# A change to a kernel

A Trainium2 kernel in raw Bass. Each change is traced through the code before it is run; then its result is given, and at the end why.

## The inputs

From the reference program:

~~~python
D_MODEL = 1024
BATCH = 1
SEQ = 256
DEPTH = 1
MEM_LEN = 256
EPS = 1e-6
DA_HEADS = 4
DA_QK_DIM = 64
DA_V_DIM = 2 * DA_QK_DIM
DA_WIDTH = DA_HEADS * DA_V_DIM
QK_WIDTH = DA_HEADS * 2 * DA_QK_DIM
POOL_WINDOWS = (2, 4, 8, 16)
POOL_GROUPS = len(POOL_WINDOWS)
POOL_WIDTH = D_MODEL - DA_WIDTH
POOL_GROUP_DIM = POOL_WIDTH // POOL_GROUPS
MIX_WIDTH = DA_WIDTH + POOL_WIDTH
IN_WIDTH = 2 * QK_WIDTH + DA_WIDTH + POOL_WIDTH
ROPE_THETA = 500000.0
ROPE_DIM = DA_QK_DIM // 4
BLOCK_Q = 128
X_HEADS = 4
X_HEAD_DIM = D_MODEL // X_HEADS
D_FF = -(-(8 * D_MODEL) // (3 * 256)) * 256
DEPTH_2 = 2
CHUNK = 64
N_MEM = 256
HEAD_DIM = 64
MIX_WIDTH_2 = (D_MODEL * 3) // 4
N_MIX_HEADS = MIX_WIDTH_2 // HEAD_DIM
MEM_WIDTH = D_MODEL - MIX_WIDTH_2
N_MEM_HEADS = MEM_WIDTH // HEAD_DIM
D_FF_2 = 2816
DECAY_LORA = 64
AAA_LORA = 64
GATE_LORA = 128
Q_BLOCK = 128
N_MIXERS = 2
N_RWKV = (DEPTH_2 + 1) // 2
N_SB = DEPTH_2 // 2
ALPHA = (2 * DEPTH_2) ** 0.25
LN_EPS = 1e-5
def setup_inputs(seed=0):
    out = dict(first_inputs(seed))
    for name, value in second_inputs(seed + 1).items():
        if name != "x":
            out[name + "_2"] = value
    return out
def setup_inputs(seed=0):
    import zlib
    import numpy as np
    out = dict(_drawn_inputs(seed))
    spreads = {}
    factors = {'lambda_k1': 3.031,
     'lambda_q2': 3.196,
     'g_subln': 4.406,
     'g_mix_post': 3.342,
     'g_x_pre': 3.855,
     'g_mem': 2.754,
     'g_x_post': 4.129,
     'g_ffn_pre': 3.661,
     'g_ffn_post': 5.366,
     'rwkv_w_up_2': 8.0,
     'rwkv_k_k_2': 2.899,
     'rwkv_lnx_g_2': 8.0,
     'rwkv_lnx_b_2': 8.0}
    for name, (base, spread) in spreads.items():
        noise = np.random.default_rng([zlib.crc32(name.encode()), seed]).standard_normal(out[name].shape)
        drawn = base * np.exp(spread * noise) if base else spread * noise
        out[name] = __import__('jax').numpy.asarray(drawn.astype(out[name].dtype))
    for name, factor in factors.items():
        out[name] = (out[name] * factor).astype(out[name].dtype)
    return out
~~~

## The kernel

This version passes the check below. Parts that the changes do not touch are left out, as marked.

~~~python
import math
from contextlib import ExitStack
import numpy as np
import concourse.bass as bass
from concourse import mybir
F32 = mybir.dt.float32
F32R = mybir.dt.float32r
I32 = mybir.dt.int32
ALU = mybir.AluOpType
ACT = mybir.ActivationFunctionType
AX = mybir.AxisListType
P = 128
T = 256
D = 1024
FF = 2816
NF = FF // P
LAM0 = 0.8 - 0.6 * math.exp(0.0)
EPS = 1e-6
LN_EPS = 1e-5
LNX_EPS = 64e-5
ALPHA = 4.0 ** 0.25
C7 = 768
NEG = -3.0e38
DEC = -math.exp(-0.5)
NR, NH = 4, 6
TAIL = {"f1": 5, "wo0": 5, "f2": 5, "f3": 5, "wo1": 5, "f4": 5}
SPARE = {"f1": 3, "wo0": 2, "f2": 5, "f3": 5, "wo1": 2, "f4": 5}
tail_of = lambda layer: TAIL.get(layer, 3)
UW = 1024
TOP = 229312
K_ID, K_AM, K_SU, K_IU, K_M1, K_SL, K_LV = 0, 128, 512, 640, 768, 896, 1024
K_ONE, K_SEL2, K_FREQ, K_BO, K_SELH = 1408, 1536, 1538, 1546, 1674
NCST = K_SELH + C7
RW = [(2304, 256), (768, 512), (1280, 256), (0, 512), (512, 256), (1536, 512), (2048, 256), (2560, 256)]
LATE = [6, 7, 0, 1, 2, 3, 4, 5]
SB = [(1536, 512)] + [(n, 256) for n in (0, 768, 2304, 256, 1024, 512, 1280, 2048)]
POOLED = [4, 5, 6, 7, 0, 1, 2, 3]
DN = [[6, 7], [0, 1]]
NI = 18
VROWS = [("pool_scale", 4), ("g_subln", 1), ("rwkv_mu_2", 20), ("rwkv_w0_2", 6), ("rwkv_a0_2", 6),
         ("rwkv_k_k_2", 6), ("rwkv_k_a_2", 6), ("rwkv_r_k_2", 6), ("rwkv_lnx_g_2", 6), ("rwkv_lnx_b_2", 6)]
NV = sum(n for _, n in VROWS)
FILL = {1: [("pT", 0)], 2: [("pT", 1), ("two", 0)], 3: [("two", 1), ("pT", 2)], 4: [("pT", 3), ("two", 2)],
        5: [("two", 3), ("nb_t", 0)], 6: [("nb_t", 1), ("kh_t", 0)], 7: [("kh_t", 1), ("bv", 0)], 8: [("bv", 1), ("bv", 2)],
        15: [("x_start", 0)], 16: [("x_start", 1)]}
FILL.update({9 + i: [("gram_b", i // 2, i % 2)] for i in range(6)})
class Steps:
    def __init__(self, sem):
        self.sem, self.n, self.value, self.written = sem, 0, {}, False
    def new(self, *names):
        self.n += 1
        for name in names:
            assert self.value.setdefault(name, self.n) == self.n, name
        return self.sem
    def by(self, *name):
        return (self.sem, self.value[name]) if self.written else (self.sem, 1)
class Dry:
    def then_inc(self, sem, n):
# ... lines 59 to 61 left out
def cols(w, k0, nk, n0, n):
    return w[k0 * P:(k0 + nk) * P, n0:n0 + n].rearrange("(k p) n -> p k n", p=P)
def chunk(name, w, n0, n, nk=8):
    per = UW // n
    return [((name, n0), cols(w, k, per, n0, n), per, n) for k in range(0, nk, per)]
# ... lines 67 to 69 left out
def weight_units(I):
    plan = []
    for n in range(4):
        plan += chunk("w_in", I["w_in"], 512 * n, 512)
    for n in range(3):
        plan += chunk("w_xkv", I["w_xkv"], 512 * n, 512)
    rows = chunk("w_out", I["w_out"], 0, D)
    mkv = [chunk("mkv", I["w_mem_kv_2"], 256 * n, 256) for n in range(2)]
    plan += [rows[k] for k in POOLED] + chunk("w_xkv", I["w_xkv"], 1536, 512)
    for n in range(2):
        plan += chunk("w_xq", I["w_xq"], 512 * n, 512)
    plan += chunk("w_xo", I["w_xo"], 0, D)
    plan += mkv[0] + ffn_units("f0", I["w_gate"], I["w_up"], I["w_down"])
    plan += ffn_units("f1", I["ffn1_w_gate_2"][0], I["ffn1_w_up_2"][0], I["ffn1_w_down_2"][0]) + mkv[1]
    for n0, n in RW:
        plan += chunk("rw", I["rwkv_w_in_2"][0], n0, n)
    rows = chunk("wo0", I["w_out_2"][0], 0, D)
    plan += [rows[k] for k in LATE]
    plan += ffn_units("f2", I["ffn2_w_gate_2"][0], I["ffn2_w_up_2"][0], I["ffn2_w_down_2"][0])
    plan += ffn_units("f3", I["ffn1_w_gate_2"][1], I["ffn1_w_up_2"][1], I["ffn1_w_down_2"][1])
    for n0, n in SB:
        plan += chunk("sb", I["sb_w_in_2"][0], n0, n)
    rows = chunk("wo1", I["w_out_2"][1], 0, D)
    plan += [rows[k] for k in LATE]
    plan += ffn_units("f4", I["ffn2_w_gate_2"][1], I["ffn2_w_up_2"][1], I["ffn2_w_down_2"][1])
    return plan
def build_program(nc, I, cst_in, band_in, out):
    es = ExitStack()
    with es:
        sem = lambda n: es.enter_context(nc.semaphore(n))
        sb = lambda n, s, d=F32: es.enter_context(nc.sbuf_tensor(n, s, d))
        pe_done, act_done, dve_done, pool_done = (Steps(sem(n)) for n in ("pe_done", "act_done", "dve_done", "pool_done"))
        raw_in = [sem(f"raw_in{i}") for i in range(NR)]
        x_in = [sem(f"x_in{rb}") for rb in range(2)]
        gain_in = [sem(f"gain_in{g}") for g in range(2)]
        first_gain_in = sem("first_gain_in")
        id_in, tab_in, mem_in, vec_in, lam_sem, pos_in, band_sem, wpool_in, lora_in, x_out = (
            sem(n) for n in ("id_in", "tab_in", "mem_in", "vec_in", "lam_sem", "pos_in", "band_sem", "wpool_in",
# ... lines 108 to 122 stand in the diff
        junk = sb("junk", [P, D])
        st = sb("st", [P, 256])
        vrow = nc.alloc_sbuf_tensor_at("vrow", [P, P], F32, offset=nc.sbuf_base)
        mk2 = sb("mk2", [P, 2, T])
        mv2 = sb("mv2", [P, 2, T])
        pos_i = sb("pos_i", [P, 2], I32)
        mhalf = sb("mhalf", [P, 24])
        base = -(-nc.sbuf_base // 64) * 64
        def lay(offset, *specs):
            made = []
            for name, shape, *dtype in specs:
                made.append(nc.alloc_sbuf_tensor_at(name, shape, dtype[0] if dtype else F32, offset=offset))
                offset += -(-4 * math.prod(shape[1:]) // 64) * 64
            return (*made, offset)
        mh, ml, above = lay(base, ("mh", [P, 8, T], F32R), ("ml", [P, 8, T], F32R))
        kxT, vx, tmp, qkT, inner = lay(above, ("kxT", [P, 8, T]), ("vx", [P, 2, D]), ("tmp0", [P, 2, D]),
                                       ("qkT", [P, 8, T]))
        xn, v_sb, u_sb, band, wpool, lam_in, rope, pT, _ = lay(
            inner, ("xn", [P, 2, D]), ("v_sb", [P, 2, 512]), ("u_sb", [P, 2, 512]), ("band", [P, 8 * T]),
            ("wpool", [P, 4, P]), ("lam_in", [P, 4, 64]), ("rope", [P, 16 * 16]), ("aT", [P, 4, 3, P]))
        xn2, pbx, pTx, m2, _ = lay(inner, ("xn2", [P, 2, D]), ("pbx", [P, 4, 2, T]), ("pTx", [P, 2, 2, T]),
                                   ("m2", [P, 2, D]))
        qk, xqT = tmp, qkT
        ffn_tiles = []
        for f in range(5):
            hb, hh, hl, _ = lay(above if f < 2 else base, (f"fhb{f}", [P, 2, 2, 512]), (f"fhh{f}", [P, 4 * f + NF * T], F32R),
# ... lines 149 to 152 left out
        for f, k in SPARE.items():
            eh, el, _ = lay(TOP - 8 * UW * k, (f"{f}eh", [P, k, UW], F32R), (f"{f}el", [P, k, UW], F32R))
# ... lines 155 to 161 left out
        gc, _ = lay(at3, ("rgc", [P, 3840]))
# ... lines 163 to 194 left out
        byh, byl, qT, kT, smq, smo, vt, m3, m3n, sa, sw, spb, spT, _ = lay(
# ... lines 196 to 198 left out
        ident = cst[:, K_ID:K_ID + P]
        C = lambda k, n, p=P: cst[0:p, k:k + n]
        M_ = lambda k, n=P: C(k, n).bitcast(I32)
# ... lines 202 to 207 left out
        for name, n in VROWS:
            vplace[name] = r0
            r0 += n
        V = lambda name, i=0, n=1: vcol[:, vplace[name] + i:vplace[name] + i + n]
        VB = lambda name: V(name, 0, 6).unsqueeze(2).to_broadcast([P, 6, T])
        R = lambda k: rope[:, 16 * k:16 * k + 16]
        R3 = lambda k: R(k).rearrange("p (b f) -> p b f", b=2)
        nlam = st[:, 66:67]
        plan = weight_units(I)
        NU = len(plan)
        UNITS = {}
        for i, (key, *_) in enumerate(plan):
            UNITS.setdefault(key, []).append(i)
        last_of = lambda layer: UNITS[layer if layer in ("wo0", "wo1") else layer + "d", 0]
        spare_at = {last_of(f)[n - k]: (f, n) for f, k in SPARE.items() for n in range(k)}
        slot_of, former, holds, n_ring = [], [], {}, 0
        for i in range(NU):
            slot_of.append(spare_at.get(i, n_ring % NH))
            n_ring += i not in spare_at
            former.append(holds.get(slot_of[i]))
            holds[slot_of[i]] = i
        def after(name, n0, j=-1):
# ... lines 230 to 240 stand in the diff
        GAINS = [I["g_mix_pre"], I["g_mem"], I["g_mix_post"], I["g_x_pre"], I["g_x_post"], I["g_ffn_pre"], I["g_ffn_post"]]
        for i, j in ((0, 0), (0, 1), (0, 2), (1, 0), (1, 1), (1, 2)):
            GAINS += [I["ln_g_2"][i, j], I["ln_b_2"][i, j]]
        gain_at = lambda n: gb[:, n % 2, :]
        gain_by = lambda n: (gain_in[n % 2], 16 * (n // 2 + n % 2)) if n else (first_gain_in, 16)
        NORMS = {"f1": (7, 0.5, "rw"), "wo0": (9, 1.0, "g2"), "f2": (11, 0.5, "g3"), "f3": (13, 0.5, "sb"),
# ... lines 247 to 255 stand in the diff
        wide_q = lambda h, tb: [(xqT[:, 2 * h + j, rows[tb]], kxT[:, 2 * h + j, :]) for j in range(2)]
        half_q = lambda mq: (lambda h, tb: [(mq[64 * (h % 2):64 * (h % 2) + 64, h // 2, rows[tb]],
                                             mk2[64 * (h % 2):64 * (h % 2) + 64, h // 2, :])])
        wide_v = lambda h: [lambda mb, j=j: vx[:, mb, (2 * h + j) * P:(2 * h + j + 1) * P] for j in range(2)]
        half_v = lambda h: [lambda mb: mv2[:, mb, (h // 2) * P:(h // 2) * P + P]]
        MEMS = {"x": (256 ** -0.5, wide_q, wide_v, pbx, pTx, (4, 5), (4, 5), (2, 3)),
                "r": (0.125, half_q(mqT), half_v, rpb, rpT, (6, 7, 4, 5), (6, 7), (6, 7)),
                "s": (0.125, half_q(smq), half_v, spb, spT, (6, 7), (0, 1), (0, 1))}
        mem_st = lambda h, k: st[:, 128 + 8 * h + k:130 + 8 * h + k]
        KEYS = (slice(0, P), slice(P, 3 * P))
        pbuf = qk[:, 0:2, :].rearrange("p b d -> p (b d)")[:, 0:1536].rearrange("p (s m k) -> p s m k", s=2, m=2)
        sc8 = 64 ** -0.5
        da_banks = lambda h: (4, 5) if h % 2 == 0 else (6, 7)
        da_st = lambda h, k, i, m=0, n=2: st[:, 72 + 16 * (h % 2) + 4 * k + 2 * i + m:72 + 16 * (h % 2) + 4 * k + 2 * i + m + n]
        pooled_T = xn[:, :, :].rearrange("p b d -> p (b d)")[:, 0:1024].rearrange("p (g t) -> p g t", g=4)
        bandv = band[:, :].rearrange("p (s g t) -> p s g t", s=2, g=4)
        dan = u_sb
        H = lambda h, ck: (slice(64 * (h % 2), 64 * (h % 2) + 64), h // 2, rows[ck])
        cut_ = lambda a, bl, w: a.rearrange("p (n two b) -> p n two b", two=2, b=bl)[:, :, w, :]
        NB = (4, 2)
        heads = lambda q: range(8 * q, 8 * q + 2 * NB[q])
        hcol = lambda h: slice(64 * (h % 8), 64 * (h % 8) + 64)
# ... lines 278 to 285 left out
        RW_OF = {n0 // P + 2 * q: n0 for n0, n in RW for q in range(n // T)}
# ... lines 287 to 289 left out
        def sync_program(sp):
            def load(i):
                _, src, nk, _ = plan[i]
# ... lines 293 to 308 left out
        def pool_program(pool):
# ... lines 310 to 357 left out
            row_power("g0", 0)
            sum_power("xo", 1)
            row_power("g0", 1)
# ... lines 361 to 363 left out
            gain(7, *dve_done.by("xn", "g0", 1))
# ... lines 365 to 406 left out
            for o, k in ((0, K_SU), (P, K_ONE), (2 * P, K_SU)):
                pool.tensor_copy(m3[:, o:o + P], C(k, P)).then_inc(pool_done.new(("m3", o)), 1)
# ... lines 409 to 436 left out
        def act_program(act):
            split = [0]
            def hi_to(n):
                for i in range(split[0], min(n, NU)):
                    act.wait_ge(raw_in[i % NR], 16 * (i // NR + 1))
                    if former[i] is not None:
                        act.wait_ge(*pe_done.by("used", former[i]))
                    elif i == UNITS["wo0", 0][6]:
# ... lines 445 to 453 left out
            def turn(name, rb):
                _, hi, _, banks = TURNS[name]
                for g in range(2):
                    act.wait_ge(*pe_done.by("turned", name, rb, g))
                    copy(hi[:, 4 * g:4 * g + 4, rows[rb]], four(banks[rb][g]), "T", name, rb, g)
# ... lines 459 to 473 left out
            def evict(name, n0, banks, dst, *label):
                for rb in range(2):
                    act.wait_ge(*pe_done.by("ps", name, n0, rb))
                    copy(dst(rb), ps[banks[rb]][:, 0:dst(rb).free_size()], *label, rb)
            def one(key, h):
                scale, _, _, pb, _, banks, *_ = MEMS[key]
                act.wait_ge(*dve_done.by("nm", key, h))
                for tb in range(2):
                    fn(pb[:, h, tb, :], pair(banks[h % len(banks)])[:, tb, :], ACT.Exp, "e", key, h, tb, scale=scale,
                       bias=mem_st(h, 2)[:, tb:tb + 1], accum_out=mem_st(h, 4)[:, tb:tb + 1])
            def turned_p(key, h):
                _, _, _, _, pT_, _, banks, _ = MEMS[key]
                act.wait_ge(*pe_done.by("pT", key, h))
                copy(pT_[:, h % 2, :, :], pair(banks[h % len(banks)]), "pT", key, h)
            def two(key, h):
                bank = MEMS[key][7][h % len(MEMS[key][7])]
                act.wait_ge(*pe_done.by("two", key, h))
                if key == "x":
                    copy(xh[:, 2 * h:2 * h + 2, :], pair(bank), "two", key, h)
# ... lines 493 to 495 left out
            def ffn(f, last):
                hb, hh, _ = ffn_tiles[f]
# ... lines 498 to 561 left out
            def mixed(q):
# ... lines 563 to 565 left out
                for k in range(2):
                    copy(xh[:, 4 + 2 * q + k, :], ps[6 + q][:, hf[k]], "mixed", q, k, scale=V("pool_scale", 2 * q + k))
# ... lines 568 to 570 left out
            def keys_of(c, banks):
                act.wait_ge(*pe_done.by("ps", "w_xkv", 512 * c))
                for q in range(2):
                    copy(kxT[:, 4 * c + 2 * q:4 * c + 2 * q + 2, :], pair(banks[q]), "kx", c, q)
# ... lines 575 to 605 left out
            for q in range(2):
                act.wait_ge(*pe_done.by("danT", q))
                copy(xh[:, 2 * q:2 * q + 2, :], pair(4 + q), "danT", q, scale=V("g_subln"))
# ... lines 609 to 621 left out
            def queries_of(c, banks):
                act.wait_ge(*pe_done.by("ps", "w_xq", 512 * c))
                for q in range(2):
                    copy(xqT[:, 4 * c + 2 * q:4 * c + 2 * q + 2, :], pair(banks[q]), "xq", c, q)
# ... lines 626 to 653 left out
            square_row("g0", 0, x[:, 0, :], "sq", "xo", 0, 1)
            more()
            act.wait_ge(*act_done.by("sq", "g0", 0))
            square_sum("xo", 1)
            turn("g0", 0)
# ... lines 659 to 661 left out
            square_row("g0", 1, x[:, 1, :], "sq", "xo", 1, 1)
            more()
            turn("g0", 1)
            ffn(0, -4)
            act.wait_ge(*act_done.by("sq", "g0", 1))
# ... lines 667 to 761 left out
            def turned(name, q, bank, n, dst):
# ... lines 763 to 770 left out
            for q in range(2):
                turned("v_t0", q, q, NB[q], Vtm[:, 0, :])
            for q in range(2):
                turned("v_t1", q, 2 + q, NB[q], Vtm[:, 1, :])
            for i in range(NI + 2):
# ... lines 776 to 785 left out
                for name, *to in FILL.get(i, ()):
# ... lines 787 to 790 left out
                    elif name == "nb_t":
                        turned("nb_t", *to, 6 + to[0], NB[to[0]], nbT)
                    elif name == "kh_t":
                        turned("kh_t", *to, 6 + to[0], NB[to[0]], khT)
# ... lines 795 to 803 left out
            hi_to(UNITS["wo0", 0][6])
# ... lines 805 to 819 left out
            hi_to(UNITS["wo0", 0][7] + 1)
# ... lines 821 to 839 left out
            def q_in(n0, bank):
                act.wait_ge(*pe_done.by("ps", "sb", n0))
                copy(qT[:, n0 // P:n0 // P + 2, :], pair(bank), "qT", n0 // T, scale=0.125)
            def k_in(n0, bank):
                act.wait_ge(*pe_done.by("ps", "sb", n0))
                copy(kT[:, n0 // P - 6:n0 // P - 4, :], pair(bank), "kT", n0 // T - 3)
# ... lines 846 to 916 left out
            hi_to(UNITS["wo1", 0][6] + 1)
# ... lines 918 to 920 left out
            hi_to(UNITS["wo1", 0][6] + 2)
            O(2)
            L(7)
            hi_to(UNITS["wo1", 0][6] + 3)
# ... lines 925 to 927 left out
            hi_to(UNITS["wo1", 0][6] + 4)
# ... lines 929 to 931 left out
            hi_to(UNITS["wo1", 0][6] + 5)
# ... lines 933 to 941 left out
        def dve_program(dve):
# ... lines 943 to 961 left out
            def turn_half(name, rb, g):
                _, hi, lo, banks = TURNS[name]
                dve.wait_ge(*act_done.by("T", name, rb, g))
                lower(lo[:, 4 * g:4 * g + 4, rows[rb]], four(banks[rb][g]), hi[:, 4 * g:4 * g + 4, rows[rb]], "T", name, rb, g)
# ... lines 966 to 1062 left out
            def one(key, h):
                scale_, _, _, pb, _, banks, *_ = MEMS[key]
                dve.wait_ge(*pe_done.by("one", key, h))
                reduce(mem_st(h, 0), pair(banks[h % len(banks)]), ALU.max, "mx", key, h)
# ... lines 1067 to 1075 left out
            def two_x(h):
                dve.wait_ge(*act_done.by("two", "x", h))
                lower(xl[:, 2 * h:2 * h + 2, :], pair((2, 3)[h % 2]), xh[:, 2 * h:2 * h + 2, :], "two", "x", h)
# ... lines 1079 to 1104 left out
            tt(R3(0), st[:, 68:70].unsqueeze(2).to_broadcast([P, 2, 8]), C(K_FREQ, 8).unsqueeze(1).to_broadcast([P, 2, 8]),
# ... lines 1106 to 1128 left out
            for rb in range(2):
                v = qk[:, rb, :].rearrange("p (h d) -> p h d", d=64)
                t1, t2 = v[:, :, 0:8], v[:, :, 8:16]
                cs, sn = (z[:, rb, :].unsqueeze(1).to_broadcast([P, 16, 8]) for z in (R3(2), R3(3)))
# ... lines 1133 to 1144 left out
            def maxima(h):
                s = h % 2
                for m in range(2):
                    dve.wait_ge(*pe_done.by("sc", h, m))
                    tt(pbuf[:, s, m, :], ps[da_banks(h)[m]][:, 0:384], C(K_AM, 384), ALU.add, "masked", h, m)
# ... lines 1150 to 1154 left out
            def weights(h):
# ... lines 1156 to 1160 left out
                tt(o2, o2, nlam.to_broadcast([P, 2]), ALU.mult, "sc_lam", h)
# ... lines 1162 to 1171 left out
            for q in range(2):
                dve.wait_ge(*act_done.by("mixed", q, 1))
                for k in range(2):
                    g = 2 * q + k
                    stt(xl[:, 4 + g, :], ps[6 + q][:, hf[k]], V("pool_scale", g), xh[:, 4 + g, :].bitcast(F32),
# ... lines 1177 to 1187 left out
            for i in range(2):
# ... lines 1189 to 1194 left out
                tt(dan[:, i, :].rearrange("p (h d) -> p h d", h=4), ps[4 + i][:, :].rearrange("p (h d) -> p h d", h=4),
                   st[:, 112 + 4 * i:116 + 4 * i].unsqueeze(2).to_broadcast([P, 4, P]), ALU.mult, "dan", i)
            lo_to(after("w_out", 0, 2))
            for q in range(2):
                dve.wait_ge(*act_done.by("danT", q))
                stt(xl[:, 2 * q:2 * q + 2, :], pair(4 + q), V("g_subln"), xh[:, 2 * q:2 * q + 2, :].bitcast(F32),
# ... lines 1201 to 1209 left out
            row_norm("q", 0, x, 3, xn2)
            add("mix", 1, tmp)
            row_mean("q", 1)
            row_norm("q", 1, x, 3, xn2)
# ... lines 1214 to 1240 left out
            row_mean("g0", 0)
            row_norm("g0", 0, x, 5, xn2)
            sum_mean("xo", 1)
            scale("xo", 1, 4, tmp)
            turn("g0", 0)
            add("xo", 1, tmp)
            more()
            row_mean("g0", 1)
            row_norm("g0", 1, x, 5, xn2)
            more()
            turn("g0", 1)
# ... lines 1252 to 1267 left out
            def scan(q):
                for k in range(2):
                    c = 2 * q + k
                    dve.wait_ge(*act_done.by("ld", c))
                    for n in range(2):
                        dve.tensor_tensor_scan(w1[:, c, rows[n]], C(K_ONE, P), LD[:, c, rows[n]], 0.0, ALU.mult,
# ... lines 1274 to 1291 left out
            tt(decay[:, :, 1:P + 1], twelve(w1), twelve(w1)[:, :, 63:64].to_broadcast([P, 12, P]), ALU.subtract, "lr")
# ... lines 1293 to 1321 left out
            z_in(2)
            def gram_a(g):
                for par in range(2):
                    dve.wait_ge(*pe_done.by("gram", g, par))
                    tt(AP[:, 8 * g + par:8 * g + 8:2, :], four((4, 6, 4)[g] + par),
                       C(K_SL, P).unsqueeze(1).to_broadcast([P, 4, P]), ALU.mult, "gram", g, par)
            def substitute(j):
                n, m = 15 - j, j + 1
                of = product[:, 0:2 * n * m].rearrange("p (s i c) -> p s i c", s=2, c=m)
                below = in_halves(inverse, 32 * m, [32, n], [1, m])
                if j:
                    dve.wait_ge(*dve_done.by("inverse", j - 1))
                tt(of, in_halves(by_tile, 33 * j + 1, [1, n], [0, m]), in_halves(inverse, 32 * j, [0, n], [1, m]),
                   ALU.mult, "product", j)
                dve.wait_ge(*dve_done.by("product", j))
                tt(below, below, of, ALU.add, "inverse", j)
            def one_x(h):
                _, _, _, _, _, banks, *_ = MEMS["r"]
                dve.wait_ge(*pe_done.by("one", "r", h))
                reduce(mem_st(h, 0), pair(banks[h]), ALU.max, "mx", "r", h)
                dve.wait_ge(*dve_done.by("mx", "r", h))
                ts(mem_st(h, 2), mem_st(h, 0), -0.125, None, ALU.mult, ALU.bypass, "nm", "r", h)
            def inv_a(i):
                lv, g = level(i)
                dve.wait_ge(*pe_done.by("q", i))
                tt(Qm[i % 3], ps[2 + i % 2][:, 0:256].rearrange("p (k t) -> p k t", k=4),
                   C(K_LV + 64 * lv, 64).unsqueeze(1).to_broadcast([P, 4, 64]), ALU.mult, "qm", i)
            def inv_b(i):
                lv, g = level(i)
                bl = 2 << lv
                xo = cut_(XIg(g).rearrange("p m t -> p (m t)"), bl, 1)
                dve.wait_ge(*pe_done.by("inv", i))
                tt(xo, xo, ps[4 + i % 2][:, 0:256].rearrange("p (n b) -> p n b", b=bl), ALU.add, "xi", i)
            def gram_b(ck, g, par, b0):
                of = lambda a, p: a[:, 4 * g + p:4 * g + p + 3:2, :]
                dve.wait_ge(*pe_done.by("ga", ck, g, par))
                dve.wait_ge(*(pool_done.by("bm1", g) if ck else pool_done.by("mr0")))
                dve.copy_predicated(of(BM[ck], par), M_(K_SU, 2 * P).unsqueeze(1).to_broadcast([P, 2, 2 * P]),
                                    pair(b0)).then_inc(dve_done.new(("bm", ck, g, par)), 1)
                dve.wait_ge(*pe_done.by("gb", ck, g, par))
                dve.copy_predicated(of(MR[ck], 1 - par), M_(K_IU).unsqueeze(1).to_broadcast([P, 2, P]),
                                    ps[b0 + 1][:, 0:T].rearrange("p (k t) -> p k t", k=2)).then_inc(dve_done.new(("mr", ck, g, par)), 1)
            def z_of(q):
                dve.wait_ge(*pe_done.by("zst", q))
                for k in range(NB[q]):
                    c = 4 * q + k
                    stt(Z0[:, c, :], ps[4 + q][:, k * P:k * P + P], zsc[:, c:c + 1], C(K_BO, P), ALU.mult, ALU.mult, "z0s", c)
            gram_a(0)
            gram_a(1)
            lo_to(after("rw", 512, 1))
            z_in(4)
            gram_a(2)
            lo_to(after("rw", 1536, 0))
# ... lines 1375 to 1437 left out
            lo_to(UNITS["wo0", 0][6])
            for ck in range(2):
                S = lambda k, q: st[:, 144 + 12 * k + 8 * q:144 + 12 * k + 8 * q + 2 * NB[q]]
                each = lambda a, q: a.unsqueeze(2).to_broadcast([P, 2 * NB[q], 64])
# ... lines 1442 to 1459 left out
            for q in range(3):
# ... lines 1461 to 1470 left out
                if q == 0:
                    lo_to(UNITS["wo0", 0][7] + 1)
# ... lines 1473 to 1530 left out
            lo_to(UNITS["wo1", 0][6] + 1)
# ... lines 1532 to 1534 left out
            lo_to(UNITS["wo1", 0][6] + 2)
            O(2)
            L(7)
            lo_to(UNITS["wo1", 0][6] + 3)
# ... lines 1539 to 1541 left out
            lo_to(UNITS["wo1", 0][6] + 4)
# ... lines 1543 to 1545 left out
            lo_to(UNITS["wo1", 0][6] + 5)
            O(5)
            ln_add("wo1")
            ffn(4, -1)
            ln_add("f4")
        def pe_program(pe):
            def mm(o, l, r, start, stop):
                return pe.matmul(o, l, r, start=start, stop=stop, skip_group_check=True)
            def three(o, lh, ll, rh, rl, start, stop):
                mm(o, lh, rh, start, False)
                mm(o, lh, rl, False, False)
                return mm(o, ll, rh, False, stop)
            def x_half(name, n0, j, rb, hi, lo, banks, turned=None):
                i = UNITS[name, n0][j]
                nk, n, h, l = unit(i)
                if rb == 0:
                    pe.wait_ge(*dve_done.by("lo", i))
                for k in range(nk):
                    kt = j * nk + k
                    if turned and kt % 4 == 0:
                        pe.wait_ge(*dve_done.by("T", turned, rb, kt // 4))
                    last = three(ps[banks[rb]][:, 0:n], hi[:, kt, rows[rb]], lo[:, kt, rows[rb]], h[:, k, :], l[:, k, :],
                                 kt == 0, kt == 7)
                came = [("ps", name, n0, rb)] if kt == 7 else []
                if rb:
                    came.append(("used", i))
# ... lines 1572 to 1584 stand in the diff
                    x_half(name, n0, j, 1, hi, lo, banks)
                    yield j
            def w_chunk(name, n0, hi, lo, banks, turned=None):
                kt = 0
                for j, i in enumerate(UNITS[name, n0]):
                    nk, n, h, l = unit(i)
                    pe.wait_ge(*dve_done.by("lo", i))
                    for k in range(nk):
                        if turned and kt % 4 == 0:
                            pe.wait_ge(*dve_done.by("T", turned, 1, kt // 4))
                        for c in range(n // P):
                            o, s = ps[banks[c // 2]][:, hf[c % 2]], slice(c * P, c * P + P)
                            mm(o, h[:, k, s], xh_of(hi, kt), kt == 0 and c % 2 == 0, False)
                            mm(o, h[:, k, s], xh_of(lo, kt), False, False)
                            last = mm(o, l[:, k, s], xh_of(hi, kt), False, kt == 7)
                        kt += 1
                    last.then_inc(pe_done.new(("used", i), *([("ps", name, n0)] if kt == 8 else [])), 1)
                    yield j
            xh_of = lambda a, kt: a[:, kt, :]
            def through(chunk_):
                for _ in chunk_:
                    pass
            def down(name, layer, hi, lo, order):
                units, tail = UNITS[name, 0], tail_of(layer)
                def part(n, rb):
                    _, _, h, l = unit(units[n])
# ... lines 1611 to 1630 left out
            def turn_half(name, rb, g):
                src, _, _, banks = TURNS[name]
                for k in range(4):
                    c = 4 * g + k
                    last = pe.transpose(ps[banks[rb][g]][:, k * P:k * P + P], src[:, rb, c * P:c * P + P], ident)
                last.then_inc(pe_done.new(("turned", name, rb, g)), 1)
# ... lines 1637 to 1653 left out
            def one(key, h):
                _, pairs, _, _, _, banks, *_ = MEMS[key]
                for tb in range(2):
                    ab = pairs(h, tb)
                    for j, (l, r) in enumerate(ab):
                        last = mm(pair(banks[h % len(banks)])[:, tb, :], l, r, j == 0, j == len(ab) - 1)
                last.then_inc(pe_done.new(("one", key, h)), 1)
            def ones(key, h0):
                _, pairs, _, _, _, banks, *_ = MEMS[key]
                for tb in range(2):
                    for h in (h0, h0 + 1):
                        (l, r), = pairs(h, tb)
                        last = mm(pair(banks[h % len(banks)])[:, tb, :], l, r, True, True)
                        if tb:
                            last.then_inc(pe_done.new(("one", key, h)), 1)
            def turned_p(key, h):
                _, _, _, pb, _, _, banks, _ = MEMS[key]
                pe.wait_ge(*dve_done.by("p", key, h, 1))
                for mb in range(2):
                    for tb in range(2):
                        last = pe.transpose(ps[banks[h % len(banks)]][:, mb * T + tb * P:mb * T + tb * P + P],
                                            pb[:, h, tb, mb * P:mb * P + P], ident)
                last.then_inc(pe_done.new(("pT", key, h)), 1)
            def two(key, h):
                _, _, tiles, _, pT_, _, _, banks = MEMS[key]
                pe.wait_ge(*act_done.by("pT", key, h))
                for j, tile in enumerate(tiles(h)):
                    for mb in range(2):
                        last = mm(ps[banks[h % len(banks)]][:, hf[j]], tile(mb), pT_[:, h % 2, mb, :], mb == 0, mb == 1)
                last.then_inc(pe_done.new(("two", key, h)), 1)
            def ffn(f, turned, rest, layer):
                hb, hh, hl = ffn_tiles[f]
                lead = 4 if layer in SPARE else 3
# ... lines 1687 to 1697 stand in the diff
                            turn_rows(hb[:, 0, :, :], 2 * q, 4 + q, "back", f, q)
# ... lines 1699 to 1705 stand in the diff
                        pe.wait_ge(*dve_done.by("hlo", f, n // 4, n % 4 // 2))
            of_x = lambda kt: xh[:, kt, :], lambda kt: xl[:, kt, :]
            pe.wait_ge(id_in, 16)
            pe.wait_ge(*dve_done.by("xn", "in", 0))
            turn("in", 0)
            x_lead("w_in", 0, (0, 1), "in")
            pe.wait_ge(*dve_done.by("xn", "in", 1))
            turn("in", 1)
            x_rest("w_in", 0, (0, 1), "in")
            for j in x_chunk("w_in", 512, xh, xl, (2, 3)):
                if j == 1:
                    pe.wait_ge(vec_in, 16 * len(VROWS))
                    pe.transpose(ps[6][:, 0:NV], vrow[0:NV, :], cst[0:NV, 0:NV]).then_inc(pe_done.new(("vrow",)), 1)
            pe.wait_ge(*act_done.by("qk", 0, 1))
            for j in x_chunk("w_in", 1024, xh, xl, (0, 1)):
                if j == 1:
                    pe.wait_ge(*dve_done.by("xn", "mem", 0))
                    pe.wait_ge(*act_done.by("vcol"))
                    turn("mem", 0)
                elif j == 2:
                    pe.wait_ge(*dve_done.by("xn", "mem", 1))
                    turn("mem", 1)
            pe.wait_ge(*act_done.by("qk", 1, 1))
            for j in x_chunk("w_in", 1536, xh, xl, (2, 3)):
# ... lines 1730 to 1757 left out
            for j in w_chunk("w_xkv", 0, mh, ml, (0, 1)):
# ... lines 1759 to 1772 left out
            for j in w_chunk("w_xkv", 512, mh, ml, (2, 3)):
# ... lines 1774 to 1786 left out
            for j in x_chunk("w_xkv", 1024, mh, ml, (0, 1)):
# ... lines 1788 to 1811 left out
            for j in range(3):
                x_half("w_xkv", 1536, j, 0, mh, ml, (2, 3))
                x_half("w_xkv", 1536, j, 1, mh, ml, (2, 3))
            pe.wait_ge(*dve_done.by("xn", "q", 0))
            turn("q", 0)
            x_half("w_xkv", 1536, 3, 0, mh, ml, (2, 3))
            pe.wait_ge(*dve_done.by("xn", "q", 1))
            turn("q", 1)
            x_half("w_xkv", 1536, 3, 1, mh, ml, (2, 3))
            pe.wait_ge(*dve_done.by("T", "q", 1, 1))
            through(w_chunk("w_xq", 0, xh, xl, (0, 1)))
            pe.wait_ge(*act_done.by("vx", 1, 1))
            for j in w_chunk("w_xq", 512, xh, xl, (2, 3)):
# ... lines 1825 to 1854 left out
            through(w_chunk("mkv", 0, mh, ml, (2,)))
            pe.wait_ge(*dve_done.by("xn", "g0", 0))
            turn("g0", 0)
# ... lines 1858 to 1861 left out
            ffn(0, "g0", turn_g0, None)
            turn_added("g1", "f0", 0)
            ffn(1, "g1", turn_added, "f0")
            for j in range(2):
                x_half("mkv", 256, j, 0, mh, ml, (2, 3))
                x_half("mkv", 256, j, 1, mh, ml, (2, 3))
# ... lines 1868 to 1876 left out
            def f_unit(q):
                for k in range(2):
                    last = mm(ps[(4, 6, 7)[q]][:, hf[k]], C(K_SELH + (2 * q + k) * P, P, 12), iT[:, :], True, True)
                last.then_inc(pe_done.new(("unit", q)), 1)
            through(w_chunk("rw", 2304, xh, xl, (0,), "rw"))
            pe.wait_ge(*act_done.by("mv2", 1))
            for j in w_chunk("rw", 768, xh, xl, (2, 3)):
# ... lines 1884 to 1890 left out
            for j in w_chunk("rw", 1280, xh, xl, (0,)):
# ... lines 1892 to 1902 left out
            for j in w_chunk("rw", 0, xh, xl, (2, 3)):
                if j == 2:
                    pe.wait_ge(*act_done.by("kk2"))
                    for tb in range(2):
                        for c in range(6):
                            last = mm(ps[4][:, 12 * tb + 2 * c:12 * tb + 2 * c + 2], LD[:, c, rows[tb]], C(K_SEL2, 2), True, True)
# ... lines 1909 to 1914 left out
            for j in w_chunk("rw", 512, xh, xl, (0,)):
# ... lines 1916 to 1926 left out
            for j in w_chunk("rw", 1536, xh, xl, (2, 3)):
# ... lines 1928 to 1931 left out
            through(w_chunk("rw", 2048, xh, xl, (0,)))
            pe.wait_ge(*act_done.by("z", 12))
            through(w_chunk("rw", 2560, xh, xl, (2,)))
            def inv_a(i):
                lv, g = level(i)
# ... lines 1937 to 1942 left out
                pe.wait_ge(*(dve_done.by("qm", i - 2) if i >= 2 else act_done.by("v_t1", i)))
                for k in range(4):
                    last = mm(bQ[:, 64 * k:64 * k + 64], AP[:, 4 * g + k, :], cut_(XI[:, 4 * g + k, :], 2 << lv, 1), True, True)
                last.then_inc(pe_done.new(("q", i)), 1)
            def inv_b(i):
# ... lines 1948 to 1950 left out
                pe.wait_ge(*dve_done.by("qm", i))
# ... lines 1952 to 2001 left out
            for i in range(NI + 2):
# ... lines 2003 to 2006 left out
                for name, *to in FILL.get(i, ()):
# ... lines 2008 to 2023 left out
                    elif name == "bv":
# ... lines 2025 to 2030 left out
                        mm(ps[6 + q % 2][:, :], C(K_BO, P), BV[:, 2 * q:2 * q + 2, :], True, True).then_inc(pe_done.new(("bo", q)), 1)
# ... lines 2032 to 2051 left out
            pe.wait_ge(*dve_done.by("qm", NI - 1))
# ... lines 2053 to 2122 left out
            def L(h):
                b, s = ps[6 + h % 2 if h < FIRST else 2], sa[:, h % NS, :]
                tri, ones = C(K_SL, P), C(K_ONE, P)
# ... lines 2126 to 2138 left out
            through(w_chunk("sb", 0, xh, xl, (2,)))
            through(w_chunk("sb", 768, xh, xl, (3,)))
            pe.wait_ge(*act_done.by("vt", 0, 1))
            through(w_chunk("sb", 2304, xh, xl, (0,)))
            S(0)
            for j in w_chunk("sb", 256, xh, xl, (1,)):
                if j == 1:
                    S(1)
            for j in w_chunk("sb", 1024, xh, xl, (2,)):
# ... lines 2148 to 2150 left out
            for j in w_chunk("sb", 512, xh, xl, (3,)):
# ... lines 2152 to 2157 left out
            for j in w_chunk("sb", 1280, xh, xl, (0,)):
# ... lines 2159 to 2164 left out
            for j in x_chunk("sb", 2048, xh, xl, (1, 2)):
# ... lines 2166 to 2211 left out
                    pe.wait_ge(*dve_done.by("later", 10))
                    L(11)
                elif n == 6:
                    O(5)
                if n >= 2:
                    pe.wait_ge(*dve_done.by("O", n - 2, 1))
            ffn(4, "g4", turn_normed, "wo1")
        act_program(Dry())
        dve_program(Dry())
        pool_program(Dry())
        pe_program(Dry())
        for steps in (pe_done, act_done, dve_done, pool_done):
            steps.n, steps.written = 0, True
        sync_program(nc.sync)
        pool_program(nc.gpsimd)
        act_program(nc.scalar)
        dve_program(nc.vector)
        pe_program(nc.tensor)
def constants():
    c = np.zeros((P, NCST), np.float32)
    i, j = np.arange(P)[:, None], np.arange(P)[None, :]
    c[:, K_ID:K_ID + P] = i == j
    c[:, K_AM:K_AM + P] = c[:, K_AM + 2 * P:K_AM + 3 * P] = np.where(j > i, np.float32(NEG), np.float32(0))
    c[:, K_SU:K_SU + P] = i < j
    c[:, K_IU:K_IU + P] = i <= j
    c[:, K_M1:K_M1 + P] = (j == i + 1) & (i % 2 == 0)
    c[:, K_SL:K_SL + P] = i > j
    for lv in range(6):
        b = 2 << lv
        odd = (np.arange(64) // b) * 2 * b + b + np.arange(64) % b
        row = np.arange(P)[:, None]
        c[:, K_LV + 64 * lv:K_LV + 64 * lv + 64] = (row // (2 * b) == odd[None, :] // (2 * b)) & (row // b % 2 == 0)
    c[:, K_ONE:K_ONE + P] = 1
    c[:, K_SEL2:K_SEL2 + 2] = i // 64 == np.arange(2)[None, :]
    c[:, K_FREQ:K_FREQ + 8] = np.float32(500000.0) ** (-np.arange(0, 16, 2, dtype=np.float32) / np.float32(16))
    c[:, K_BO:K_BO + P] = i // 64 == j // 64
    f = np.arange(C7)[None, :]
    c[0:12, K_SELH:K_SELH + C7] = np.arange(12)[:, None] == f // 64
    s = np.arange(T)[:, None, None]
    w = np.array([2, 4, 8, 16])[None, :, None]
    t = np.arange(T)[None, None, :]
    band = np.where((s <= t) & (s > t - w), np.float32(1) / np.minimum(t + 1, w).astype(np.float32), np.float32(0))
    band = (band - (s == t)).astype(np.float32)
    band = band.reshape(2, P, 4, T).transpose(1, 0, 2, 3).reshape(P, 8 * T)
    return c, np.ascontiguousarray(band)
NAMES = [
    "x", "mem", "positions", "g_mix_pre", "w_in", "lambda_q1", "lambda_k1", "lambda_q2", "lambda_k2", "g_subln",
    "w_pool", "pool_scale", "w_out", "g_mix_post", "g_x_pre", "g_mem", "w_xq", "w_xkv", "w_xo", "g_x_post",
    "g_ffn_pre", "w_gate", "w_up", "w_down", "g_ffn_post", "mem_2", "ffn1_w_gate_2", "ffn1_w_up_2",
    "ffn1_w_down_2", "ffn2_w_gate_2", "ffn2_w_up_2", "ffn2_w_down_2", "ln_g_2", "ln_b_2", "w_out_2",
    "w_mem_kv_2", "rwkv_w_in_2", "rwkv_mu_2", "rwkv_w0_2", "rwkv_w_up_2", "rwkv_a0_2", "rwkv_a_up_2",
    "rwkv_g_up_2", "rwkv_k_k_2", "rwkv_k_a_2", "rwkv_r_k_2", "rwkv_lnx_g_2", "rwkv_lnx_b_2", "sb_w_in_2",
]
def kernel(**inputs):
# ... lines 2266 to 2281 left out
~~~

## The check

Each version is built for the chip and then run in the instruction-level simulator with its race detector on. The run must end, and the outputs must be finite and agree with the reference within bounds. A version can fail by a data race, a semaphore race, a deadlock, NaN or inf, wrong values, a read of memory that it has not written, or a refusal by the build. The simulator fills memory that was never written with NaN and refuses most reads of bytes that still belong to an earlier tile.

## Change 1, to the kernel above

~~~diff
--- before.py
+++ after.py
@@ -108,15 +108,19 @@
                              "lora_in", "x_out"))
         ps = [es.enter_context(nc.psum_tensor(f"ps{i}", [P, 512], F32)) for i in range(8)]
         raw = sb("raw", [P, NR, UW])
-        wh = sb("wh", [P, NH, UW + 4], F32R)[:, :, 0:UW]
-        wl = sb("wl", [P, NH, UW + 4], F32R)[:, :, 0:UW]
+        wh = sb("wh", [P, NH, UW + 16], F32R)
+        wl = sb("wl", [P, NH, UW + 16], F32R)
         x = sb("xres", [P, 2, D])
         gb = sb("gb", [P, 2, D])
         at = nc.sbuf_base
         sb("odd", [P, 8])
         at += 32
-        xh = sb("xh", [P, 8, T + 4], F32R)[:, :, 0:T]
-        xl = sb("xl", [P, 8, T + 4], F32R)[:, :, 0:T]
+        xh_all = sb("xh", [P, 8 * T + 32], F32R)
+        xl_all = sb("xl", [P, 8 * T + 32], F32R)
+        rows_at = lambda a, o: a[:, o:o + 8 * T].rearrange("p (k t) -> p k t", t=T)
+        xh, xl = rows_at(xh_all, 0), rows_at(xl_all, 0)
+        x_off = [(24, 24), (28, 28), (8, 8), (24, 8), (0, 0)]
+        xhs, xls = [rows_at(xh_all, a) for a, _ in x_off], [rows_at(xl_all, b) for _, b in x_off]
         xf = nc.alloc_sbuf_tensor_at("xf", [P, 2, 2048], F32, offset=at)
         cst = sb("cst", [P, NCST])
         vcol = sb("vcol", [P, NV])
@@ -230,11 +234,20 @@
             turn_of = lambda i: i - NH if i in spare_at else former[i]
             return next((i for i in range(NH, NU) if turn_of(i) > UNITS[name, n0][j]), NU)
         after_first = lambda layer: after(layer if layer in ("wo0", "wo1") else layer + "d", 0, -tail_of(layer))
+        def unit_at(i):
+            name, n0 = plan[i][0]
+            if name[0] != "f":
+                return 0, 0
+            if name[2] == "d":
+                return ((0, 0), (4, 4), (8, 8), (16, 16), (0, 8))[min(4, (i - UNITS[plan[i][0]][0]) // 4)]
+            by = ((0, 0), (8, 8), (0, 8), (16, 16), (0, 16), (4, 4))
+            return ((0, 0), (8, 8), (4, 4), (16, 16), (8, 0), (0, 8))[n0 // 512] if name[2] == "g" else by[n0 // 512]
         def slot(tiles, i):
             if i in spare_at:
                 f, n = spare_at[i]
                 return spare[f][tiles][:, n, :]
-            return (wh, wl)[tiles][:, slot_of[i], :]
+            o = unit_at(i)[tiles]
+            return (wh, wl)[tiles][:, slot_of[i], o:o + UW]
         def unit(i):
             _, _, nk, n = plan[i]
             return nk, n, *(slot(t, i).rearrange("p (k n) -> p k n", k=nk) for t in range(2))
@@ -247,9 +260,10 @@
                  "wo1": (15, 1.0, "g4"), "f4": (17, 0.5, None)}
         TURNS = {"in": (xn, xh, xl, ((2, 3), (4, 5))), "mem": (xn, mh, ml, ((4, 5), (6, 7))),
                  "q": (xn2, xh, xl, ((4, 5), (6, 7))), "m2": (m2, mh, ml, ((0, 1), (6, 7))),
-                 "g0": (xn2, xh, xl, ((4, 5), (6, 7)))}
+                 "g0": (xn2, xhs[0], xls[0], ((4, 5), (6, 7)))}
         for name in ("g1", "rw", "g2", "g3", "sb", "g4"):
-            TURNS[name] = (x, xh, xl, ((4, 5), (6, 7)))
+            f = int(name[1]) if name[0] == "g" else None
+            TURNS[name] = (x, *((xh, xl) if f is None else (xhs[f], xls[f])), ((4, 5), (6, 7)))
         TO_FFN = ["g0", "g1", "g2", "g3", "g4"]
         wide_of = lambda c: min(512, FF - 512 * c) // T
         fmem = lambda f: ffn_tiles[f][0][:, :, :, :].rearrange("p s b n -> p (s b n)").rearrange("p (b n) -> p b n", b=2)
@@ -1572,13 +1586,15 @@
                 if came:
                     last.then_inc(pe_done.new(*came), 1)
             def x_lead(name, n0, banks, turned, lead=3):
+                _, h, l, _ = TURNS[turned]
                 for j in range(lead):
-                    x_half(name, n0, j, 0, xh, xl, banks, turned)
+                    x_half(name, n0, j, 0, h, l, banks, turned)
             def x_rest(name, n0, banks, turned, lead=3):
+                _, h, l, _ = TURNS[turned]
                 for j in range(lead, 4):
-                    x_half(name, n0, j, 0, xh, xl, banks, turned)
+                    x_half(name, n0, j, 0, h, l, banks, turned)
                 for j in range(4):
-                    x_half(name, n0, j, 1, xh, xl, banks, turned)
+                    x_half(name, n0, j, 1, h, l, banks, turned)
             def x_chunk(name, n0, hi, lo, banks):
                 for j in range(len(UNITS[name, n0])):
                     x_half(name, n0, j, 0, hi, lo, banks)
@@ -1687,11 +1703,11 @@
                 x_lead(f"f{f}g", 0, (2, 3), turned, lead)
                 rest(turned, layer, 1)
                 x_rest(f"f{f}g", 0, (2, 3), turned, lead)
-                through(x_chunk(f"f{f}u", 0, xh, xl, (6, 7)))
+                through(x_chunk(f"f{f}u", 0, xhs[f], xls[f], (6, 7)))
                 for c in range(1, 6):
                     if c > 1:
                         pe.wait_ge(*act_done.by("silu", f, c - 1, 1))
-                    through(w_chunk(f"f{f}g", 512 * c, xh, xl, (0, 1)))
+                    through(w_chunk(f"f{f}g", 512 * c, xhs[f], xls[f], (0, 1)))
                     if c == 1:
                         pe.wait_ge(*dve_done.by("mul", f, 0, 1))
                         for q in range(2):
@@ -1699,7 +1715,7 @@
                         pe.wait_ge(*act_done.by("silu", f, 0, 1))
                     else:
                         pe.wait_ge(*dve_done.by("mul", f, c - 1, 1))
-                    through(w_chunk(f"f{f}u", 512 * c, xh, xl, (2, 3)))
+                    through(w_chunk(f"f{f}u", 512 * c, xhs[f], xls[f], (2, 3)))
                 pe.wait_ge(*act_done.by("silu", f, 5, 0))
                 for n in down(f"f{f}d", f"f{f}", lambda kt: hh[:, kt, :], lambda kt: hl[:, kt, :], range(NF)):
                     if n % 2 == 0:
~~~

### Trace

1. The hunks, in order.
- Hunk 1: `wh`, `wl` widen from `UW + 4` to `UW + 16` per slot and lose their slice. `xh`, `xl` become views of flat `xh_all`, `xl_all` of `8 * T + 32` words, with row pitch 256 in place of 260. Five shifted views `xhs`, `xls` appear. The fixed alias `xf` stays at `at`.
- Hunk 2: `unit_at(i)` gives an offset per unit and per tile, and `slot` applies it to ring slots.
- Hunk 3: `TURNS["g0".."g4"]` point at `xhs[f]`, `xls[f]`. "rw" and "sb" keep `xh`, `xl`.
- Hunk 4: `x_lead` and `x_rest` take hi and lo from `TURNS[turned]`.
- Hunks 5 and 6: the gate and up chunks of `ffn` read `xhs[f]`, `xls[f]`.
No semaphore, wait or PSUM bank changes.

2. Space. Old `xh`: 8 × 260 = 2080 words. New: 2048 + 32 = 2080 words, 8320 bytes, so `xh_all`, `xl_all` and the range under `xf` keep their sizes. `wh` and `wl` each grow 6 × 12 × 4 = 288 bytes, 576 together, a multiple of 64, so `base` rises by 576. The layouts at lines 149 to 198 are left out, so the gap to the spares at `TOP - 8 * UW * k` cannot be summed.

3. Bounds and legality. The largest x offset is 28: 28 + 2048 = 2076 ≤ 2080. The largest unit offset is 16: 16 + 1024 = 1040, exactly the slot width. All offsets are multiples of 4 words, 16 bytes. The Trainium skill, "SBUF — State Buffer", requires an operand to start at a multiple of its element size, which holds. The `rearrange` acts on a contiguous slice of 2048 with `t=256`; dim 0 remains the partition.

4. `unit_at` by hand. Names beginning with "f" are those of `ffn_units`: "f0g", "f0u", "f0d", as `UNITS[f"f{f}g", 0]` and `layer + "d"` imply. "w_in", "mkv", "rw", "sb", "wo0" return (0, 0). Gate and up: `n0 // 512` runs 0 to 5 for FF = 2816 (2560 // 512 = 5), and both tuples have six entries. Down: 22 units; positions 0–3 give (0,0), 4–7 (4,4), 8–11 (8,8), 12–15 (16,16), 16–21 are clamped by `min(4, …)` to (0,8). Every index is in range.

5. Do weight writer and reader agree? `unit(i)` builds PE's views from `slot(t, i)`. The writes in `hi_to` (lines 445 to 453) and `lo_to` are left out. With `wh` now unsliced, a direct `wh[:, slot]` write would have width 1040; the last return of `slot`, picked by the `tiles` argument, is the only printed route to those tiles. Reuse: unit i overwrites words o..o+1024 of its own slot only, after `act.wait_ge(*pe_done.by("used", former[i]))`. That wait covers the previous holder whatever its offset, and no offset crosses into the next slot.

6. Do x writer and readers agree? ACT `turn` writes `hi[:, 4g:4g+4, rows[rb]]` from `TURNS[name]`; DVE `turn_half` writes `lo` from the same table. In `ffn(f)` the lead and rest now read `TURNS[turned]`, and the others read `xhs[f]`. Calls printed: `ffn(0, "g0")`, `ffn(1, "g1")`, `ffn(4, "g4")`; `TO_FFN` pairs gf with f, and `int(name[1])` gives the same f. `x_lead("w_in", …, "in")` gets `xh`, `xl` as before. `w_chunk("rw", 2304, xh, xl, …, "rw")` matches `TURNS["rw"]`. All eight chunks and both row halves of the shifted view are written by the two turns before being read.

7. Overlap inside one view. `x_lead` reads rb 0 columns while ACT may write rb 1. In view offset o, chunk k, rb 0 is o+256k..+128 and rb 1 is o+256k+128..+256. These are disjoint, as before.

8. Overlap between views: does a turn write bytes that the previous user, at another offset, still reads? With a shift, rb 0 of the new view covers part of rb 1 of the old one. For g0 (offset 24), chunk 0 rb 0 is words 24..152, which reaches old rb 1 (128..256). The old reader is `w_xo` on PE, over `xh` written by `two`. On PE, the `w_xo` work lies before `through(w_chunk("mkv", 0, …))`, which precedes `turn("g0", 0)`. ACT's write waits on `pe_done.by("turned", "g0", 0, g)`, attached to a transpose. The Trainium skill, "PSUM — Partial Sum Buffer", states that matmuls start and complete in program order, so that count covers every earlier PE read. DVE readers of `xh` (`lower` in `two_x`) precede the `w_xo` matmuls that consume their `xl`.

9. The same question for the later turns.
- g1 (28 after 24): `turn_added("g1", "f0", 0)` follows `ffn(0)`, whose last x reads are the up chunk c = 5, before the whole down pass. Closed by "turned".
- rw (0 after 28): follows the x reads of `ffn(1)`, whose last are again the up chunk c = 5; the `mkv` halves read `mh`, `ml`.
- g2 (8 after 0, written while "wo0" finishes): `down` has a tail of 5 units split by rb. The concern is whether tail matmuls for rb 1 come after `turn g2, 0`. Lines 1611 to 1630 are left out. In the printed `ffn`, `down` is exhausted in its `for n in down(...)` loop with no turn in it, and after the "wo1" loop comes `ffn(4, "g4", turn_normed, "wo1")`, where only `rest(turned, layer, 1)` stands between lead and rest. The rb 0 turn for g4 is not printed, but g4 has offset (0,0), identical to `xh`.
- g2 rb 0 chunk k covers 8+256k..136+256k, 8 words into old rb 1. It conflicts only if wo0's rb 1 tail were issued after that turn; the printed code for g0 and g1 issues the turn after the projection ends.
- g3 (24, 8 after 8, 8) and sb (0 after 24, 8): follow x reads that end before the down pass, and the down pass reads `hh`, `hl`.

10. The alias `xf`. It spans 16384 bytes from `at`, over all of `xh_all` and most of `xl_all`. Its users are left out. The shifted views stay inside the same two allocations that the old padded tiles filled, and they are written only at FFN entry: g1 before the RWKV phase, g2, row block by row block, after the wo0 projection and norm of those rows. A turn there waits on PE work downstream of the whole mixer.

11. Unshifted users with the new pitch: `copy(xh[:, 2h:2h+2, :], pair(bank))` and the `stt` into `xl[:, 2q:2q+2, :]` now write contiguous 512 words in a [2, 256] shape, still legal. `of_x` reads the same views that the mixers write.

12. Weighing. Writers and readers of every shifted view come from the same table, bounds hold exactly, and no wait was removed. The riskiest new access is ACT's write of `xhs[2]` rb 0 over words that wo0 read as rb 1; it is closed by `act.wait_ge(*pe_done.by("turned", name, rb, g))` as long as the turn follows the tail on PE. The second risk is the 576-byte rise of `base` against the spares. Neither is shown to fail by the printed lines. The forecast is a pass.

Verdict before the run: it passes the check (chance of passing: 82 in 100).

### Result

The version read memory that it had not written, or went out of bounds.

~~~text
RuntimeError: Attempt to read data for sbuf tensor fhl1_74 (id: 47) accessed memory that's potentially conflicting with
  - f1eh_84 (line 138, 
~~~

## Trying a fix

The message says that a read of `fhl1` meets bytes that `f1eh` may hold; the rest is cut. Steps 2 and 12 left this risk open. Hunk 1 raised `base` by 6 × 12 × 4 × 2 = 576 bytes. `fhb1`, `fhh1` and likely `fhl1` are stacked upward from `above`, which moves with `base`, while `f1eh` is fixed at `TOP - 24576` = 204736. If `fhl1` is as wide as `fhh1`, the stack takes 8192 + 2 × 22592 bytes. With a likely 16384-byte reserve below the first tensor, its end moves from 204352 to 204928, 192 bytes too far. `f2` to `f4`, at `base` with five spares, have likely the same overrun. Lowering `base` would serve all of them. Trimming the slot pad does so without changing `SPARE` or any wait.

~~~diff
--- before.py
+++ after.py
@@ -109,6 +109,6 @@
         ps = [es.enter_context(nc.psum_tensor(f"ps{i}", [P, 512], F32)) for i in range(8)]
         raw = sb("raw", [P, NR, UW])
-        wh = sb("wh", [P, NH, UW + 16], F32R)
-        wl = sb("wl", [P, NH, UW + 16], F32R)
+        wh = sb("wh", [P, NH, UW + 8], F32R)
+        wl = sb("wl", [P, NH, UW + 8], F32R)
         x = sb("xres", [P, 2, D])
         gb = sb("gb", [P, 2, D])
@@ -240,7 +240,7 @@
                 return 0, 0
             if name[2] == "d":
-                return ((0, 0), (4, 4), (8, 8), (16, 16), (0, 8))[min(4, (i - UNITS[plan[i][0]][0]) // 4)]
-            by = ((0, 0), (8, 8), (0, 8), (16, 16), (0, 16), (4, 4))
-            return ((0, 0), (8, 8), (4, 4), (16, 16), (8, 0), (0, 8))[n0 // 512] if name[2] == "g" else by[n0 // 512]
+                return ((0, 0), (4, 4), (8, 8), (8, 0), (0, 8))[min(4, (i - UNITS[plan[i][0]][0]) // 4)]
+            by = ((0, 0), (8, 8), (0, 8), (8, 0), (0, 4), (4, 4))
+            return ((0, 0), (8, 8), (4, 4), (4, 0), (8, 0), (0, 8))[n0 // 512] if name[2] == "g" else by[n0 // 512]
         def slot(tiles, i):
             if i in spare_at:
~~~

A pad of 8 words raises `base` by only 6 × 4 × 4 × 2 = 192 bytes over the passing kernel, against a likely room of 384 below the spares. The largest offset, 8, ends at 1032, exactly the slot width, and each group keeps its own pair of offsets. The left-out mixer layouts may have less than 192 bytes of room below `wo0` or `wo1` spares; that is the main risk. Waits and x views stay unchanged, so a pass is likely. Chance of passing: 83 in 100.

The patched version passed the check.

The pass confirms that lowering `base` cures the overlap without adding any order; the patched version was not run on a chip. The 192-byte overrun and the 384 bytes of room rest on guesses at left-out lines, the width of `fhl1` and the reserve, which the pass does not measure. The patch gives up the 16-word weight offsets, while every group keeps distinct pairs. The x views stay as changed.

## Why change 1 failed

The rule comes from the code and the message: `lay` places tensors by `alloc_sbuf_tensor_at` at hand-made offsets, so tensors that are live together must be given disjoint bytes by the arithmetic itself. Before the change, by the estimate above, only a gap of a few hundred bytes between the stack on `base` and the spares hung from `TOP` kept them apart. A chip would be harmed too (not run): either write order corrupts a matmul operand.

The trace in hindsight. Step 2 found the 576-byte rise, then stopped: "The layouts at lines 149 to 198 are left out, so the gap to the spares at `TOP - 8 * UW * k` cannot be summed." That was assumed, not tried. Every `sb` allocation from `raw` to `mhalf` is printed, as are `lay`, `above`, the shapes of `fhb` and `fhh`, and `SPARE["f1"]` = 3. The unprinted shape of `fhl` has a floor of `NF * T` words, since `down` is given `hl[:, kt, :]` with `range(NF)`. The reserve below `raw` is not in the printed code, so the sum is an estimate. With the 16 KiB of DMA scratch that the Trainium skill gives in "SBUF — State Buffer", placed below `raw`, even that floor ends past the start of `f1eh`. `TOP` sits 64 bytes under 224 KiB, a sign of tight packing.

Step 12 then ranked this as "the second risk" and let it go as not shown to fail. Its first risk, the write of `xhs[2]` over words that wo0 reads, was no established fault: the patched version leaves those lines alone and passes the check. Step 9's closing for g2 rested on analogy with g0 and g1, not on a quoted line.

To carry over. When a change enlarges any tensor below a computed `base` in a kernel that places tensors by hand, add up in bytes the end of each layout stacked on `base` and compare it with every layout hung from a fixed top that is live at the same time. Where one shape is not printed, use the least size that its reads imply: an overlap at that size is a fault, but a gap at that size does not prove that the real tensor fits.
